# A change to a kernel

A Trainium2 kernel in Tile. Each change is traced through the code before it is run; then its result is given, and at the end why.

## The inputs

From the reference program:

~~~python
D_MODEL = 2048
BATCH = 1
SEQ = 256
DEPTH = 2
N_MIXERS = 2
N_RET_LAYERS = (DEPTH + 1) // 2
N_MLA_LAYERS = DEPTH // 2
EPS = 1e-6
ROPE_BASE = 10000.0
BLOCK = 128
RET_HEADS = 8
RET_DK = D_MODEL // RET_HEADS
RET_DV = 2 * RET_DK
RET_WIDTH = RET_HEADS * RET_DV
RET_QK = RET_HEADS * RET_DK
RET_IN = 2 * RET_QK + 2 * RET_WIDTH
MLA_HEADS = 16
MLA_NOPE = 128
MLA_ROPE = 64
MLA_V = 128
MLA_Q_RANK = 512
MLA_KV_RANK = 512
MLA_WIDTH = MLA_HEADS * MLA_V
MLA_IN = MLA_Q_RANK + MLA_KV_RANK + MLA_ROPE + MLA_WIDTH
DEPTH_2 = 1
HEAD_DIM = 64
A_HEADS = 8
A_WIDTH = A_HEADS * HEAD_DIM
CHUNK = 128
B_WIDTH = 768
CONV_WIDTH = 3
DILATION_PATTERNS = ((128, 1), (512, 4), (2048, 16))
C_HEADS_PER_PATTERN = 4
C_HEADS = C_HEADS_PER_PATTERN * len(DILATION_PATTERNS)
C_WIDTH = C_HEADS * HEAD_DIM
D_MIX = A_WIDTH + B_WIDTH + C_WIDTH
PROJ_SIZES = (A_WIDTH, A_WIDTH, B_WIDTH, B_WIDTH, B_WIDTH, C_WIDTH, C_WIDTH, C_WIDTH)
D_IN_PROJ = sum(PROJ_SIZES)
D_FF = 4 * D_MODEL
def setup_inputs(seed=0):
    out = dict(first_inputs(seed))
    for name, value in second_inputs(seed + 1).items():
        if name != "x":
            out[name + "_2"] = value
    return out
def setup_inputs(seed=0):
    import zlib
    import numpy as np
    out = dict(_drawn_inputs(seed))
    spreads = {}
    factors = {'ada_b': 4.454,
     'ret_gn_g': 4.329,
     'mla_q_norm_g': 8.0,
     'mla_kv_norm_g': 8.0,
     'attn_norm_2': 2.737,
     'q_norm_2': 41.705,
     'k_norm_2': 38.638,
     'mlp_norm_2': 11.439,
     'sgu_b_2': 4.865}
    for name, (base, spread) in spreads.items():
        noise = np.random.default_rng([zlib.crc32(name.encode()), seed]).standard_normal(out[name].shape)
        drawn = base * np.exp(spread * noise) if base else spread * noise
        out[name] = jnp.asarray(drawn.astype(out[name].dtype))
    for name, factor in factors.items():
        out[name] = (out[name] * factor).astype(out[name].dtype)
    return out
~~~

## The kernel

This version passes the check below. Parts that the changes do not touch are left out, as marked.

~~~python
import math
from collections import deque
from contextlib import ExitStack
import numpy as np
import concourse.bass as bass
import concourse.tile as tile
from concourse import mybir
from concourse._compat import with_exitstack
F32 = mybir.dt.float32
BF16 = mybir.dt.bfloat16
F32R = mybir.dt.float32r
I32 = mybir.dt.int32
AF = mybir.ActivationFunctionType
# ... lines 14 to 20 stand in the diff
MT = 2
KT = D // P
EPS = 1e-6
NEG = -1e30
RH, RDK, RDV = 8, 256, 512
MH, NOPE, ROPE, MV = 16, 128, 64, 128
MLA_SCALE = (NOPE + ROPE) ** -0.5
CH, HD = 12, 64
DFF = 4 * D
TWO_PI = 2.0 * math.pi
MAGIC = 12582912.0
def _pi_parts():
    parts, rest = [], TWO_PI
    for _ in range(3):
        m, e = math.frexp(rest)
        p = math.floor(m * 256.0) / 256.0 * 2.0**e
        parts.append(p)
        rest -= p
    parts.append(float(np.float32(rest)))
    return parts
@with_exitstack
def tile_model(ctx: ExitStack, tc: tile.TileContext, A: dict, out: bass.AP):
    nc = tc.nc
    V, SC, G, PE, SY = nc.vector, nc.scalar, nc.gpsimd, nc.tensor, nc.sync
    const = ctx.enter_context(tc.tile_pool(name="const", bufs=1))
    raws = ctx.enter_context(tc.tile_pool(name="raws", bufs=6))
    wspl = ctx.enter_context(tc.tile_pool(name="wspl", bufs=3))
# ... lines 48 to 54 stand in the diff
        return psA.tile([P, MT, 512], F32, name=name, tag="acc")
    def tp_tile(name):
        return psT.tile([P, 512], F32, name=name, tag="tp")
    def mm_tile(name):
        return psT.tile([P, 512], F32, name=name, tag="mm")
# ... lines 60 to 143 stand in the diff
        return f"{s}_{uid[0]}"
    last_pe = [None]
    def in_order(ins):
        if last_pe[0] is not None:
            tc.add_manual_dep(ins.ins, last_pe[0].name,
                              mybir.DependencyInfo(mybir.DependencyClass.NoSync, mybir.DependencyReason.DATA),
                              reason="in_order")
        last_pe[0] = ins.ins
        return ins
    bg = deque()
    def bg_step(n=1):
        for _ in range(n):
            if bg:
                bg.popleft()()
    def split(dst, src, scale=None, n=None):
        hi, lo = dst[:, 0], dst[:, 1]
        if scale is None:
            SC.activation(hi, src, AF.Copy)
            V.tensor_tensor(out=lo, in0=src, in1=hi.bitcast(F32), op=ALU.subtract)
        else:
            SC.activation(hi, src, AF.Copy, scale=scale)
            V.scalar_tensor_tensor(out=lo, in0=src, scalar=scale, in1=hi.bitcast(F32),
                                   op0=ALU.mult, op1=ALU.subtract)
# ... lines 167 to 170 left out
        f(PE.matmul(o, ah, bh, start=start, stop=False))
        f(PE.matmul(o, ah, bl, start=False, stop=False))
        f(PE.matmul(o, al, bh, start=False, stop=stop))
    def gemm(acc, lhs, pieces, kts, ncols, first, last, bgn=0, kstep=2):
        i, nk = 0, len(kts)
        while i < nk:
# ... lines 177 to 179 left out
            raw = raws.tile([P, kstep, ncols], F32, name=nm("raw"), tag="raw")
            c0 = 0
            for w, lo_c, hi_c in pieces:
                SY.dma_start(
                    raw[:, :g, c0:c0 + hi_c - lo_c],
                    w[kts[i] * P:(kts[i] + g) * P, lo_c:hi_c].rearrange("(k p) n -> p k n", p=P))
                c0 += hi_c - lo_c
            ws = wspl.tile([P, 2, kstep, ncols], F32R, name=nm("ws"), tag="ws")
            split(ws[:, :, :g], raw[:, :g])
            for j in range(g):
                t, q = lhs(kts[i + j])
                for mt in range(MT):
                    m = slice(mt * P, (mt + 1) * P)
                    mm3(acc[:, mt, :ncols], (t[:, 0, q, m], t[:, 1, q, m]), (ws[:, 0, j], ws[:, 1, j]),
                        first and i + j == 0, last and i + j == nk - 1, order=False)
            i += g
            if bgn:
                bg_step(bgn)
    def lhs_of(tiles):
        return lambda kt: (tiles[kt // 4], kt % 4)
# ... lines 200 to 254 stand in the diff
        V.tensor_reduce(out=t, in_=stt, axis=AX.X, op=ALU.add)
        r = small.tile([P, MT], F32, name=nm(name), tag=name, bufs=1)
        rstd_of(r, t, 1.0 / D)
        return r
    def transposeT(src, nblk, name):
        views = []
        for b0 in range(0, nblk, 2):
            ps = tp_tile(nm(name))
            n = min(2, nblk - b0)
            for b in range(n):
                for mt in range(MT):
                    in_order(PE.transpose(ps[:, b * S + mt * P:b * S + (mt + 1) * P], src(b0 + b, mt), ident))
# ... lines 267 to 288 stand in the diff
        for b0, nb, ps in transposeT(lambda b, mt: xs[n][:, mt, b * P:(b + 1) * P], 4, "tp_u"):
            for b in range(nb):
                q = b0 + b
                split(t[:, :, q], ps[:, b * S:(b + 1) * S], scale=col[:, n * 4 + q:n * 4 + q + 1])
        return t
# ... lines 294 to 297 left out
    w_in = A["ret_w_in"][0]
    QK = RH * RDK
    def ret_pieces(h, which):
        if which == "qk":
            return [(w_in, h * RDK, (h + 1) * RDK), (w_in, QK + h * RDK, QK + (h + 1) * RDK)]
# ... lines 303 to 321 stand in the diff
            acc = acc_tile(nm("accp"))
            gemm(acc, lhs_of(hT), ret_pieces(*cw), kts, 512, True, True, bgn=per)
            if gi == 0:
                if ci % 2 == 0:
                    pt = heap.tile([P, 2, MT, 512], F32, name=nm("part"), tag="T")
                part_tiles[cw] = pt[:, ci % 2]
                SC.activation(part_tiles[cw], acc, AF.Copy)
            else:
                V.tensor_tensor(out=part_tiles[cw], in0=acc, in1=part_tiles[cw], op=ALU.add)
            if not emitted and not bg:
                emitted = True
                mod_hT(0, x, r0, nxt, hT)
        if not emitted:
# ... lines 335 to 345 stand in the diff
        ro = work.tile([P, MT, 512], F32, name=nm("rope"), tag="rope")
        for mt in range(MT):
            t = work.tile([P, 512], F32, name=nm("rt"), tag="tmp")
            t4 = t.rearrange("p (a b f) -> p a b f", a=2, b=2)
            o4 = ro[:, mt].rearrange("p (a f) -> p a f", f=P)
            V.tensor_tensor(out=o4, in0=src[:, mt].rearrange("p (a f) -> p a f", f=P),
                            in1=cosT[:, mt].unsqueeze(1).to_broadcast([P, 4, P]), op=ALU.mult)
            V.tensor_tensor(out=t.rearrange("p (a f) -> p a f", f=P), in0=src[:, mt].rearrange("p (a f) -> p a f", f=P),
                            in1=sinT[:, mt].unsqueeze(1).to_broadcast([P, 4, P]), op=ALU.mult)
            r4 = ro[:, mt].rearrange("p (a b f) -> p a b f", a=2, b=2)
            for b in range(2):
                V.tensor_tensor(out=r4[:, :, b], in0=r4[:, :, b], in1=t4[:, :, 1 - b],
                                op=ALU.add if b else ALU.subtract)
        qk = work.tile([P, 2, 4, S], F32R, name=nm("qkT"), tag="qkT")
        for b0, n, ps in transposeT(lambda b, mt: ro[:, mt, b * P:(b + 1) * P], 4, "tp_qk"):
            split(qk[:, :, b0:b0 + 2].rearrange("p h b s -> p h (b s)"), ps)
# ... lines 362 to 368 stand in the diff
        for j in range(2):
            a = lambda m: (qk[:, 0, 2 + j, m * P:(m + 1) * P], qk[:, 1, 2 + j, m * P:(m + 1) * P])
            mm3(ps[:, 0:256], a(0), (qk[:, 0, j], qk[:, 1, j]), j == 0, j == 1)
        for j in range(2):
            a = lambda m: (qk[:, 0, 2 + j, m * P:(m + 1) * P], qk[:, 1, 2 + j, m * P:(m + 1) * P])
            mm3(ps[:, 256:384], a(1), (qk[:, 0, j, P:S], qk[:, 1, j, P:S]), j == 0, j == 1)
        sf = work.tile([P, 384], F32, name=nm("sf"), tag="sf", bufs=2)
        V.tensor_tensor(out=sf[:, 0:S], in0=ps[:, 0:S], in1=dec, op=ALU.mult)
        V.tensor_tensor(out=sf[:, S:384], in0=ps[:, S:384], in1=dec[:, 0:P], op=ALU.mult)
        ss = work.tile([P, 2, 384], F32R, name=nm("ss"), tag="ss", bufs=2)
        split(ss, sf)
        return ss
    def ret_v(h, src):
        v = work.tile([P, 2, MT, 512], F32R, name=nm("v"), tag="v")
        split(v, src)
# ... lines 384 to 407 left out
        for b0, nb, ps in transposeT(lambda b, mt: y[:, mt, b * P:(b + 1) * P], 4, "tp_y"):
# ... lines 409 to 412 left out
    def proj(pieces, tiles, ncols=512, bgn=0, kts=None):
        acc = acc_tile(nm("acc"))
        gemm(acc, lhs_of(tiles), pieces, kts or list(range(KT)), ncols, True, True, bgn=bgn)
        return acc
    bgc = [0]
    def ret_head_part(h):
        dec = load_decay(h)
# ... lines 420 to 424 left out
    def ret_stage(h, stage, bgn=1):
# ... lines 426 to 435 left out
    def out_chunk(w, tiles, n, kts, bgn=0, g=None):
        acc = proj([(w, n * 512, (n + 1) * 512)], tiles, bgn=bgn, kts=kts)
# ... lines 438 to 445 left out
    for h in range(NPH):
        ret_head_part(h)
        if h < 3:
            which = ("qk", "v", "g")[h]
            acc = proj(ret_pieces(NPH, which), hT, bgn=1)
            if h % 2 == 0:
                pt4 = heap.tile([P, 2, MT, 512], F32, name=nm("part"), tag="T")
            part_tiles[NPH, which] = pt4[:, h % 2]
            SC.activation(part_tiles[NPH, which], acc, AF.Copy)
    ret_head_part(NPH)
    for n in range(4):
        out_chunk(w_o, yT, n, list(range(0, 16)), bgn=1, g=gate[0, n])
# ... lines 458 to 460 left out
    st1_ = stat_tile("st1")
    for n in range(4):
        out_chunk(w_o, yT, n, list(range(16, 32)), bgn=1, g=gate[0, n])
        add_stat(st1_, n, x[n])
    while bg:
        bg_step()
    r1 = finish_rstd(st1_, "r1")
# ... lines 468 to 475 stand in the diff
    cmask = work.tile([P, S], F32, name="cmask", tag="D", bufs=3)
    G.dma_start(cmask, A["k_mask"][3])
    def latent(c0, gcol):
# ... lines 479 to 485 stand in the diff
        cn = work.tile([P, MT, 512], F32, name=nm("cn"), tag="y")
        for mt in range(MT):
            SC.activation(cn[:, mt], acc[:, mt], AF.Copy, scale=rs[:, mt:mt + 1])
        t = heap_T(nm("cT"))
        for b0, nb, ps in transposeT(lambda b, mt: cn[:, mt, b * P:(b + 1) * P], 4, "tp_c"):
            for b in range(nb):
                q = b0 + b
                split(t[:, :, q], ps[:, b * S:(b + 1) * S], scale=gcol[:, q:q + 1])
        return {0: t}
# ... lines 495 to 501 stand in the diff
        for b in range(2):
            V.tensor_tensor(out=d4[:, :, b], in0=s4[:, :, b],
                            in1=cos32[mt].unsqueeze(1).to_broadcast([P, nh, 32]), op=ALU.mult)
            V.tensor_tensor(out=t[:, :, b], in0=s4[:, :, 1 - b],
# ... lines 506 to 525 stand in the diff
    def probs_T(pr):
        ps = tp_tile(nm("tp_p"))
        for i in range(3):
            in_order(PE.transpose(ps[:, i * P:(i + 1) * P], pr[:, i * P:(i + 1) * P], ident))
        ss = work.tile([P, 2, 384], F32R, name=nm("pT"), tag="ss", bufs=2)
        split(ss, ps[:, :384])
        return ss
    def attn_v(o, n, ss, v0, v1):
        if n == 0:
            mm3(o, (ss[:, 0, 0:P], ss[:, 1, 0:P]), v0, True, True)
        else:
            mm3(o, (ss[:, 0, P:S], ss[:, 1, P:S]), v0, True, False)
# ... lines 538 to 544 stand in the diff
        for mt in range(MT):
            a3 = acc[:, mt, 0:384].rearrange("p (h d) -> p h d", h=2)
            SC.activation(qs[:, mt, 0:256].rearrange("p (h d) -> p h d", h=2), a3[:, :, 0:NOPE], AF.Copy)
            rope_small(qs[:, mt, 256:384].rearrange("p (h d) -> p h d", h=2), a3[:, :, NOPE:192], mt, 2)
        qT = work.tile([P, 2, 3, S], F32R, name=nm("qT"), tag="qkT")
        for b0, nb, ps in transposeT(lambda b, mt: qs[:, mt, b * P:(b + 1) * P], 3, "tp_q"):
            split(qT[:, :, b0:b0 + nb].rearrange("p h b s -> p h (b s)"), ps[:, :nb * S])
        acc = acc_tile(nm("acckv"))
        gemm(acc, lhs_of(ckvT), [(w_ukv, p * 512, (p + 1) * 512)], list(range(4)), 512, True, True, bgn=1)
        a4 = acc.rearrange("p m (h e d) -> p m h e d", h=2, e=2)
        ks = work.tile([P, MT, 2, P], F32, name=nm("ks"), tag="tmp")
        kv = work.tile([P, 2, 4, S], F32R, name=nm("kv"), tag="v")
        for mt in range(MT):
            SC.activation(ks[:, mt], a4[:, mt, :, 0], AF.Copy)
            split(kv[:, :, 2 + mt].rearrange("p s (h d) -> p s h d", h=2), a4[:, mt, :, 1])
        for b0, nb, ps in transposeT(lambda b, mt: ks[:, mt, b], 2, "tp_k"):
            split(kv[:, :, 0:2].rearrange("p h b s -> p h (b s)"), ps)
        rden = small.tile([P, 4], F32, name=nm("rden"), tag="rden", bufs=2)
# ... lines 563 to 565 left out
        for hh in range(2):
            rb = slice(hh * ROPE, (hh + 1) * ROPE)
            ps = mm_tile(nm("ps_sc"))
            for n, (a, b) in enumerate(SEG):
                w = b - a
                t = slice(n * P, (n + 1) * P)
                mm3(ps[:, a:b], (qT[:, 0, hh, t], qT[:, 1, hh, t]), (kv[:, 0, hh, :w], kv[:, 1, hh, :w]), True, False)
                mm3(ps[:, a:b], (qT[rb, 0, 2, t], qT[rb, 1, 2, t]), (krT[rb, 0, :w], krT[rb, 1, :w]), False, True)
            pr = work.tile([P, 384], F32, name=nm("pr"), tag="sf", bufs=2)
            ix = [2 * hh, 2 * hh + 1]
            softmax_rows(ps, cmask, SEG, MLA_SCALE, pr, mx[:, 2 * hh:2 * hh + 2],
                         [mx[:, i:i + 1] for i in ix], [den[:, i:i + 1] for i in ix])
            prs.append(pr)
        sss = [probs_T(pr) for pr in prs]
        o_ps = mm_tile(nm("ps_o"))
        for hh in range(2):
            vh = lambda m: (kv[:, 0, 2 + m, hh * P:(hh + 1) * P], kv[:, 1, 2 + m, hh * P:(hh + 1) * P])
            for n in range(MT):
                attn_v(o_ps[:, (n * 2 + hh) * P:(n * 2 + hh + 1) * P], n, sss[hh], vh(0), vh(1))
        V.reciprocal(rden, den)
# ... lines 586 to 594 stand in the diff
        t = yT[p // 2]
        ps = transposeT(lambda b, mt: og[:, mt, b], 2, "tp_o")[0][2]
# ... lines 597 to 612 stand in the diff
    sf2 = stat_tile("sf2")
    fgb = []
    uT = {}
    for n in range(4):
        out_chunk(A["mla_w_out"][0], yT, n, list(range(KT)), g=gate[1, n])
        fg = work.tile([P, 512], F32, name=nm("fgb"), tag="bc", bufs=4)
        G.dma_start(fg, A["final_norm_g"][n * 512:(n + 1) * 512].partition_broadcast(P))
        fgb.append(fg)
        add_stat(st2_, n, x[n])
        t = work.tile([P, MT, 512], F32, name=nm("xf"), tag="y")
        V.tensor_tensor(out=t, in0=x[n], in1=fg.unsqueeze(1).to_broadcast([P, MT, 512]), op=ALU.mult)
        add_stat(sf2, n, t)
        uT[n] = scaled_T(x, n, fag)
    r1 = finish_rstd(st2_, "r1b")
    tot = small.tile([P, MT], F32, name="totf", tag="tot", bufs=2)
    V.tensor_reduce(out=tot, in_=sf2, axis=AX.X, op=ALU.add)
    V.tensor_tensor(out=tot, in0=tot, in1=r1, op=ALU.mult)
    V.tensor_tensor(out=tot, in0=tot, in1=r1, op=ALU.mult)
# ... lines 631 to 633 left out
    V.tensor_tensor(out=rr, in0=r1, in1=r2, op=ALU.mult)
    def rows_scaled(dst, acc, ncols, func=AF.Copy, r=rr):
        for mt in range(MT):
            SC.activation(dst[:, mt], acc[:, mt, :ncols], func, scale=r[:, mt:mt + 1])
    w_in = A["w_in_2"][0]
    O_U, O_V, O_B, O_C, O_X, O_Q, O_K, O_VC = 0, 512, 1024, 1792, 2560, 3328, 4096, 4864
    masks = []
    for i in range(3):
        m_ = work.tile([P, S], F32, name=f"mask{i}", tag="D", bufs=3)
# ... lines 643 to 647 left out
    co = heap.tile([P, MT, CH, HD], F32, name="co", tag="T")
    def head_normT(acc, gcol, tag):
        qs = work.tile([P, MT, 384], F32, name=nm("qs2"), tag="rope")
        rows_scaled(qs, acc, 384)
        sq = work.tile([P, MT, 384], F32, name=nm("sq2"), tag="y")
        V.tensor_tensor(out=sq, in0=qs, in1=qs, op=ALU.mult)
        sm = small.tile([P, 12], F32, name=nm("sm"), tag="sm")
        V.tensor_reduce(out=sm, in_=sq.rearrange("p m (h d) -> p (m h) d", d=HD), axis=AX.X, op=ALU.add)
        rs = small.tile([P, 12], F32, name=nm("rs2"), tag="rs2")
        rstd_of(rs, sm, 1.0 / HD)
        q3 = qs.rearrange("p m (h d) -> p (m h) d", d=HD)
        V.tensor_tensor(out=q3, in0=q3, in1=rs.unsqueeze(2).to_broadcast([P, 12, HD]), op=ALU.mult)
        qT = work.tile([P, 2, 3, S], F32R, name=nm("qT2"), tag=tag)
        for b0, nb, ps in transposeT(lambda b, mt: qs[:, mt, b * P:(b + 1) * P], 3, "tp_q2"):
            split(qT[:, :, b0:b0 + nb].rearrange("p h b s -> p h (b s)"), ps[:, :nb * S], scale=gcol)
# ... lines 663 to 670 stand in the diff
            split(vv[:, :, mt], acc[:, mt, :384], scale=rr[:, mt:mt + 1])
        for b in range(3):
            prs = []
            for i in range(2):
                h = half * 6 + 2 * b + i
                rb = slice(i * HD, i * HD + HD)
                ps = mm_tile(nm("ps_s2"))
                for n, (a, e) in enumerate(SEG):
                    w = e - a
                    t = slice(n * P, (n + 1) * P)
                    mm3(ps[:, a:e], (qT[rb, 0, b, t], qT[rb, 1, b, t]), (kT[rb, 0, b, :w], kT[rb, 1, b, :w]), True, True)
                pr = work.tile([P, 384], F32, name=nm("pr2"), tag="sf", bufs=2)
                softmax_rows(ps, masks[h // 4], SEG, CSC, pr, cm[:, :, h], [cm[:, n, h:h + 1] for n in range(2)],
                             [cden[:, n, h:h + 1] for n in range(2)])
                prs.append(pr)
# ... lines 686 to 693 left out
            h0 = half * 6 + 2 * b
            SC.activation(co[:, :, h0:h0 + 2], o4, AF.Copy)
    mM = small.tile([P, MT, 4], F32, name="mM", tag="mM", bufs=1)
    V.tensor_tensor(out=mM, in0=cm[:, :, 0:4], in1=cm[:, :, 4:8], op=ALU.max)
    V.tensor_tensor(out=mM, in0=mM, in1=cm[:, :, 8:12], op=ALU.max)
    ce = small.tile([P, MT, CH], F32, name="ce", tag="ce", bufs=1)
    for p_ in range(3):
        V.tensor_tensor(out=ce[:, :, 4 * p_:4 * p_ + 4], in0=cm[:, :, 4 * p_:4 * p_ + 4], in1=mM, op=ALU.subtract)
    SC.activation(ce, ce, AF.Exp, scale=CSC)
    ct = small.tile([P, MT, CH], F32, name="ct", tag="ct", bufs=1)
    V.tensor_tensor(out=ct, in0=ce, in1=cden, op=ALU.mult)
    V.tensor_tensor(out=mM, in0=ct[:, :, 0:4], in1=ct[:, :, 4:8], op=ALU.add)
    V.tensor_tensor(out=mM, in0=mM, in1=ct[:, :, 8:12], op=ALU.add)
    V.reciprocal(mM, mM)
    for p_ in range(3):
        V.tensor_tensor(out=ce[:, :, 4 * p_:4 * p_ + 4], in0=ce[:, :, 4 * p_:4 * p_ + 4], in1=mM, op=ALU.mult)
    co3 = co.rearrange("p m h d -> p (m h) d")
    V.tensor_tensor(out=co3, in0=co3,
                    in1=ce.rearrange("p m h -> p (m h)").unsqueeze(2).to_broadcast([P, MT * CH, HD]), op=ALU.mult)
    yT = {}
    cof = co.rearrange("p m h d -> p m (h d)")
    KC = 10
    for b0, nb, ps in transposeT(lambda b, mt: cof[:, mt, b * P:(b + 1) * P], 6, "tp_yc"):
        for b in range(nb):
            kt = KC + b0 + b
            if kt // 4 not in yT:
                yT[kt // 4] = heap_T(nm("yT2"))
        kt = KC + b0
# ... lines 722 to 729 left out
        ps = tp_tile(nm("tp_sg"))
        for i in range(4):
            PE.transpose(ps[:, i * P:(i + 1) * P], sg[:, h4 * 4 + i], ident)
        V.tensor_tensor(out=sgf[:, h4 * 4:h4 * 4 + 4], in0=ps.rearrange("p (h i) -> p h i", h=4),
                        in1=tri.unsqueeze(1).to_broadcast([P, 4, P]), op=ALU.mult)
    split(sgT, sgf)
    acc = proj([(w_in, O_V, O_V + 512)], uT)
    av = work.tile([P, 2, MT, 512], F32R, name="av", tag="v")
    for mt in range(MT):
        split(av[:, :, mt], acc[:, mt], scale=rr[:, mt:mt + 1])
    acc = proj([(w_in, O_U, O_U + 512)], uT)
    au = work.tile([P, MT, 512], F32, name="au", tag="g", bufs=GB)
    rows_scaled(au, acc, 512)
    ya = work.tile([P, MT, 512], F32, name="ya", tag="y")
    for h4 in range(2):
        ps = mm_tile(nm("ps_sg"))
        for i in range(4):
            h = h4 * 4 + i
            o = ps[:, i * P:(i + 1) * P].rearrange("p (c d) -> p c d", c=2)
            mm3(o, (sgT[:, 0, h], sgT[:, 1, h]),
                (av[:, 0, :, h * HD:(h + 1) * HD], av[:, 1, :, h * HD:(h + 1) * HD]), True, True)
# ... lines 751 to 757 stand in the diff
        split(yT[0][:, :, b0:b0 + 2].rearrange("p h b s -> p h (b s)"), ps)
    yT[1] = heap_T("yTb")
    for half in range(2):
        c0 = half * 384
        cs_ = work.tile([P, MT, 384], F32, name=nm("cs"), tag="g", bufs=GB)
        rows_scaled(cs_, proj([(w_in, O_C + c0, O_C + c0 + 384)], uT, ncols=384), 384)
        acc = proj([(w_in, O_X + c0, O_X + c0 + 384)], uT, ncols=384)
        z = work.tile([P, MT, 384], F32, name=nm("z"), tag="rope")
        for mt in range(MT):
            V.scalar_tensor_tensor(out=z[:, mt], in0=acc[:, mt, :384], scalar=rr[:, mt:mt + 1], in1=cs_[:, mt],
                                   op0=ALU.mult, op1=ALU.mult)
        zT = work.tile([P, 3, S + 2], F32, name=nm("zT"), tag="v")
        V.memset(zT[:, :, 0:2], 0.0)
        for b0, nb, ps in transposeT(lambda b, mt: z[:, mt, b * P:(b + 1) * P], 3, "tp_z"):
# ... lines 772 to 778 stand in the diff
                                       op0=ALU.mult, op1=ALU.add)
        bs_ = work.tile([P, MT, 384], F32, name=nm("bsc"), tag="y")
        rows_scaled(bs_, proj([(w_in, O_B + c0, O_B + c0 + 384)], uT, ncols=384), 384)
        for b0, nb, ps in transposeT(lambda b, mt: bs_[:, mt, b * P:(b + 1) * P], 3, "tp_b"):
            V.tensor_tensor(out=cv[:, b0:b0 + nb], in0=ps[:, :nb * S].rearrange("p (b s) -> p b s", s=S),
                            in1=cv[:, b0:b0 + nb], op=ALU.mult)
        for b in range(3):
            kt = 4 + half * 3 + b
            split(yT[kt // 4][:, :, kt % 4], cv[:, b])
    for n in range(4):
        for mt in range(MT):
            V.scalar_tensor_tensor(out=x[n][:, mt], in0=x[n][:, mt], scalar=r1[:, mt:mt + 1], in1=fgb[n],
                                   op0=ALU.mult, op1=ALU.mult)
# ... lines 792 to 830 left out
def _constants():
# ... lines 832 to 834 left out
    freq = np.power(f(10000.0), -np.arange(0, 256, 2, dtype=f) / f(256)).astype(f)
# ... lines 836 to 842 left out
        same = (a - b) % (dil or 1) == 0
# ... lines 844 to 867 left out
~~~

## The check

Each version is built for the chip and then run in the instruction-level simulator with its race detector on. The run must end, and the outputs must be finite and agree with the reference within bounds. A version can fail by a data race, a semaphore race, a deadlock, NaN or inf, wrong values, a read of memory that it has not written, or a refusal by the build. The simulator fills memory that was never written with NaN and refuses most reads of bytes that still belong to an earlier tile. Tile gives a tile its slot at its first write; tiles of one tag take their slots in the order in which the code first writes them, while other ready work may be reordered; a deadlock over slots is found when the kernel is built.

## Change 1, to the kernel above

~~~diff
--- before.py
+++ after.py
@@ -14,7 +14,8 @@
 ALU = mybir.AluOpType
 AX = mybir.AxisListType
 GB = 2
-MLA_ORDER = ["g0", "p0", "g1", "p1", "p2", "g2", "p3", "p4", "g3", "p5", "p6", "p7"]
+GROUPS = [2, 2, 3, 4, 5]
+MLA_ORDER = ["g0", "p0", "g1", "p1", "p2", "g2", "p3", "p4", "g3", "p5", "g4", "p6", "p7"]
 P = 128
 D = 2048
 S = 256
@@ -48,7 +49,7 @@
     heap = ctx.enter_context(tc.tile_pool(name="heap", bufs=10))
     xpool = ctx.enter_context(tc.tile_pool(name="xpool", bufs=4))
     work = ctx.enter_context(tc.tile_pool(name="work", bufs=1))
-    small = ctx.enter_context(tc.tile_pool(name="small", bufs=2))
+    small = ctx.enter_context(tc.tile_pool(name="small", bufs=1))
     psA = ctx.enter_context(tc.tile_pool(name="psA", bufs=2, space=bass.MemoryType.PSUM))
     psT = ctx.enter_context(tc.tile_pool(name="psT", bufs=2, space=bass.MemoryType.PSUM))
     def acc_tile(name):
@@ -60,84 +61,38 @@
     def heap_T(name):
         return heap.tile([P, 2, 4, S], F32R, name=name, tag="T")
     ident = const.tile([P, P], F32, name="ident")
-    G.dma_start(ident, A["k_ident"])
-    ct_ = work.tile([16, P], F32, name="ct_", tag="sf", bufs=2)
-    SY.dma_start(ct_, A["c"].rearrange("o (r p) -> (o r) p", p=P))
-    st1 = work.tile([P, P], F32, name="st1", tag="v")
-    V.memset(st1[0:32], 0.0)
-    G.dma_start(st1[16:48], A["norm_g"].rearrange("l (r p) -> (l r) p", p=P))
-    G.dma_start(st1[48:80], A["ret_gn_g"].rearrange("l (r p) -> (l r) p", p=P))
-    G.dma_start(st1[80:96], A["final_norm_g"].rearrange("(r p) -> r p", p=P))
-    G.dma_start(st1[96:112], A["attn_norm_2"].rearrange("l (r p) -> (l r) p", p=P))
-    G.dma_start(st1[112:128], A["mlp_norm_2"].rearrange("l (r p) -> (l r) p", p=P))
-    st2 = work.tile([P, P], F32, name="st2", tag="D", bufs=3)
-    for l in range(2):
-        G.dma_start(st2[32 * l:32 * l + 32],
-                    A["ada_b"][l, 0:2 * D].rearrange("(r p) -> r p", p=P))
-    G.dma_start(st2[64:72], A["sgu_b_2"][0])
-    G.dma_start(st2[72:90], A["conv_w_2"][0].rearrange("i (r p) -> (i r) p", p=P))
-    for i in range(2):
-        G.dma_start(st2[90:91, HD * i:HD * i + HD], A["q_norm_2"])
-        G.dma_start(st2[91:92, HD * i:HD * i + HD], A["k_norm_2"])
-    G.dma_start(st2[92:96], A["mla_q_norm_g"][0].rearrange("(r p) -> r p", p=P))
-    G.dma_start(st2[96:100], A["mla_kv_norm_g"][0].rearrange("(r p) -> r p", p=P))
-    freq = work.tile([P, P], F32, name="freq", tag="qkT")
-    G.dma_start(freq, A["k_freq"].partition_broadcast(P))
-    posi = const.tile([P, MT], I32, name="posi")
-    for mt in range(MT):
-        G.dma_start(posi[:, mt:mt + 1],
-                    A["positions"][:, mt * P:(mt + 1) * P].rearrange("o p -> p o"))
+    cst = work.tile([16, P], F32, name="cst", tag="sf", bufs=2)
+    SY.dma_start(cst, A["c"].rearrange("o (r p) -> (o r) p", p=P))
+    SC.dma_start(ident, A["k_ident"])
     x = [xpool.tile([P, MT, 512], F32, name=f"x{n}", tag="x") for n in range(4)]
     for n in range(4):
         SY.dma_start(x[n], A["x"][0, :, n * 512:(n + 1) * 512].rearrange("(m p) d -> p m d", p=P))
+    st1 = work.tile([P, P], F32, name="st1", tag="v")
+    SC.dma_start(st1[0:32], A["norm_g"].rearrange("l (r p) -> (l r) p", p=P))
+    for l in range(2):
+        SC.dma_start(st1[32 + 32 * l:64 + 32 * l], A["ada_b"][l, 0:2 * D].rearrange("(r p) -> r p", p=P))
     ones = const.tile([P, P], F32, name="ones")
     V.memset(ones, 1.0)
     mhalf = const.tile([P, 32], F32, name="mhalf")
     V.memset(mhalf, -0.5)
     cact = const.tile([P, KT], F32, name="cact")
     tp = tp_tile("tp_c0")
-    PE.transpose(tp[:, 0:16], ct_, ident[0:16, 0:16])
+    PE.transpose(tp[:, 0:16], cst, ident[0:16, 0:16])
     SC.activation(cact, tp[:, 0:16], AF.Silu)
-    cols1 = const.tile([P, P], F32, name="cols1")
-    cols2 = const.tile([P, 100], F32, name="cols2")
+    cols1 = const.tile([P, 96], F32, name="cols1")
     tp = tp_tile("tp_cols")
-    PE.transpose(tp[:, 0:P], st1, ident)
-    V.tensor_copy(cols1, tp[:, 0:P])
-    tp = tp_tile("tp_cols2")
-    PE.transpose(tp[:, 0:100], st2[0:100], ident[0:100, 0:100])
-    V.tensor_copy(cols2, tp[:, 0:100])
-    ngc = [cols1[:, 16:32], cols1[:, 32:48]]
-    gnc = cols1[:, 48:80]
-    mgc = cols1[:, 112:128]
-    shb = [cols2[:, 0:16], cols2[:, 32:48]]
-    scb = [cols2[:, 16:32], cols2[:, 48:64]]
-    fag = const.tile([P, KT], F32, name="fag")
-    V.tensor_tensor(out=fag, in0=cols1[:, 80:96], in1=cols1[:, 96:112], op=ALU.mult)
+    PE.transpose(tp[:, 0:96], st1[0:96], ident[0:96, 0:96])
+    SC.activation(cols1, tp[:, 0:96], AF.Copy)
+    ngc = [cols1[:, 0:16], cols1[:, 16:32]]
+    shb = [cols1[:, 32:48], cols1[:, 64:80]]
+    scb = [cols1[:, 48:64], cols1[:, 80:96]]
     def rstd_of(dst, total, scale):
         n = dst.shape[-1] if len(dst.shape) == 2 else None
-        t = small.tile(list(total.shape), F32, name="rs_t", tag="rs_t", bufs=3)
+        t = small.tile(list(total.shape), F32, name="rs_t", tag="rs_t", bufs=2)
         V.tensor_scalar(out=t, in0=total, scalar1=scale, scalar2=EPS, op0=ALU.mult, op1=ALU.add)
         m = mhalf[:, 0:n] if n is not None else mhalf[:, 0:total.shape[1] * total.shape[2]].rearrange(
             "p (a b) -> p a b", a=total.shape[1])
         G.tensor_tensor(out=dst, in0=t, in1=m, op=ALU.pow)
-    cosT = const.tile([P, MT, P], F32, name="cosT")
-    sinT = const.tile([P, MT, P], F32, name="sinT")
-    posf = const.tile([P, MT], F32, name="posf")
-    V.tensor_copy(posf, posi)
-    ang = work.tile([P, MT, P], F32, name="ang", tag="g", bufs=GB)
-    rn = work.tile([P, MT, P], F32, name="rn", tag="rope")
-    for mt in range(MT):
-        V.tensor_scalar(out=ang[:, mt], in0=freq, scalar1=posf[:, mt:mt + 1], scalar2=None, op0=ALU.mult)
-    V.tensor_scalar(out=rn, in0=ang, scalar1=1.0 / TWO_PI, scalar2=MAGIC, op0=ALU.mult, op1=ALU.add)
-    V.tensor_scalar(out=rn, in0=rn, scalar1=MAGIC, scalar2=None, op0=ALU.subtract)
-    for p_ in _pi_parts():
-        V.scalar_tensor_tensor(out=ang, in0=rn, scalar=-p_, in1=ang, op0=ALU.mult, op1=ALU.add)
-    V.tensor_scalar(out=ang, in0=ang, scalar1=3.1415925, scalar2=-3.1415925, op0=ALU.min, op1=ALU.max)
-    SC.activation(sinT, ang, AF.Sin)
-    V.tensor_scalar(out=rn, in0=ang, scalar1=-1.0, scalar2=None, op0=ALU.mult)
-    V.tensor_tensor(out=rn, in0=rn, in1=ang, op=ALU.max)
-    V.tensor_scalar(out=rn, in0=rn, scalar1=-1.0, scalar2=math.pi / 2, op0=ALU.mult, op1=ALU.add)
-    SC.activation(cosT, rn, AF.Sin)
     uid = [0]
     def nm(s):
         uid[0] += 1
@@ -200,55 +155,60 @@
     Acol = [const.tile([P, KT], F32, name=f"Acol{l}") for l in range(2)]
     Bcol = [const.tile([P, KT], F32, name=f"Bcol{l}") for l in range(2)]
     gate = {}
-    def ada_items(l, part, c0, ncols):
-        kk = 1024 // ncols
+    def ada_items(src, shape, reduce):
+        size = math.prod(shape)
+        kk = max(1, 1024 // size)
         st = {}
+        def view(ap):
+            return ap.rearrange("p (a b) -> p a b", a=shape[0]) if len(shape) == 2 else ap
         def load(i):
             def f():
                 if i == 0:
-                    st["acc"] = work.tile([P, 512], F32, name=nm("aacc"), tag="aacc")
-                acc = st["acc"][:, :ncols]
-                raw = raws.tile([P, kk, ncols], F32, name=nm("araw"), tag="raw")
-                base = part * D + c0
-                SY.dma_start(raw, A["ada_w"][l, i * kk * P:(i + 1) * kk * P, base:base + ncols].rearrange(
-                    "(k p) n -> p k n", p=P))
+                    st["acc"] = work.tile([P, 1024], F32, name=nm("aacc"), tag="aacc")[:, :size]
+                raw = raws.tile([P, kk, size], F32, name=nm("araw"), tag="raw")
+                for j in range(kk):
+                    SY.dma_start(view(raw[:, j]), src(slice((i * kk + j) * P, (i * kk + j + 1) * P)))
                 for j in range(kk):
                     kt = i * kk + j
                     if kt == 0:
-                        V.tensor_scalar(out=acc, in0=raw[:, j], scalar1=cact[:, 0:1], scalar2=None, op0=ALU.mult)
+                        V.tensor_scalar(out=st["acc"], in0=raw[:, j], scalar1=cact[:, 0:1], scalar2=None,
+                                        op0=ALU.mult)
                     else:
-                        V.scalar_tensor_tensor(out=acc, in0=raw[:, j], scalar=cact[:, kt:kt + 1], in1=acc,
-                                               op0=ALU.mult, op1=ALU.add)
+                        V.scalar_tensor_tensor(out=st["acc"], in0=raw[:, j], scalar=cact[:, kt:kt + 1],
+                                               in1=st["acc"], op0=ALU.mult, op1=ALU.add)
             return f
-        def reduce_cols():
+        return [load(i) for i in range(KT // kk)] + [lambda: reduce(st["acc"])]
+    def mod_items(l, c0, ncols):
+        w = A["ada_w"][l][:, 0:2 * D].rearrange("k (s c) -> k s c", s=2)
+        n = ncols // P
+        def reduce(acc):
             ps = tp_tile(nm("tp_ada"))
-            n = ncols // P
-            for q in range(n):
-                PE.matmul(ps[:, q:q + 1], st["acc"][:, q * P:(q + 1) * P], ones[:, 0:1], start=True, stop=True)
-            k0 = c0 // P
-            ks = slice(k0, k0 + n)
-            if part == 0:
-                V.tensor_tensor(out=Bcol[l][:, ks], in0=ps[:, :n], in1=shb[l][:, ks], op=ALU.add)
-            else:
-                t = small.tile([P, 4], F32, name=nm("sct"), tag="sct")
-                V.tensor_tensor(out=t[:, :n], in0=ps[:, :n], in1=scb[l][:, ks], op=ALU.add)
-                V.scalar_tensor_tensor(out=Acol[l][:, ks], in0=t[:, :n], scalar=1.0, in1=ngc[l][:, ks],
-                                       op0=ALU.add, op1=ALU.mult)
-        def reduce_gate():
-            t = work.tile([P, 512], F32, name=nm("gate"), tag="bc", bufs=4)
-            G.dma_start(t, A["ada_b"][l, 2 * D + c0:2 * D + c0 + 512].partition_broadcast(P))
-            ps = tp_tile(nm("tp_gate"))
-            PE.matmul(ps, ones, st["acc"], start=True, stop=True)
-            V.tensor_tensor(out=t, in0=ps, in1=t, op=ALU.add)
-            gate[l, c0 // 512] = t
-        items = [load(i) for i in range(KT // kk)]
-        items.append(reduce_gate if part == 2 else reduce_cols)
-        return items
+            for q in range(2 * n):
+                PE.matmul(ps[:, q:q + 1], acc[:, q * P:(q + 1) * P], ones[:, 0:1], start=True, stop=True)
+            ks = slice(c0 // P, c0 // P + n)
+            t = small.tile([P, 4], F32, name=nm("sct"), tag="sct")
+            V.tensor_tensor(out=t[:, :n], in0=ps[:, n:2 * n], in1=scb[l][:, ks], op=ALU.add)
+            V.scalar_tensor_tensor(out=Acol[l][:, ks], in0=t[:, :n], scalar=1.0, in1=ngc[l][:, ks],
+                                   op0=ALU.add, op1=ALU.mult)
+            V.tensor_tensor(out=Bcol[l][:, ks], in0=ps[:, :n], in1=shb[l][:, ks], op=ALU.add)
+        return ada_items(lambda r: w[r, :, c0:c0 + ncols], (2, ncols), reduce)
+    def gate_items(l, c0, ncols):
+        w = A["ada_w"][l]
+        def reduce(acc):
+            for q in range(ncols // 512):
+                b = 2 * D + c0 + q * 512
+                t = work.tile([P, 512], F32, name=nm("gate"), tag="bc", bufs=4)
+                SY.dma_start(t, A["ada_b"][l, b:b + 512].partition_broadcast(P))
+                ps = tp_tile(nm("tp_gate"))
+                PE.matmul(ps, ones, acc[:, q * 512:(q + 1) * 512], start=True, stop=True)
+                V.tensor_tensor(out=t, in0=ps, in1=t, op=ALU.add)
+                gate[l, c0 // 512 + q] = t
+        return ada_items(lambda r: w[r, 2 * D + c0:2 * D + c0 + ncols], (ncols,), reduce)
     def stat_tile(name):
         return small.tile([P, MT, 4], F32, name=nm(name), tag="stat", bufs=2)
     def add_stat(stt, n, src):
         for mt in range(MT):
-            j = work.tile([P, 512], BF16, name=nm("junk"), tag="ht")
+            j = work.tile([P, 512], BF16, name=nm("junk"), tag="tmp")
             SC.activation(j, src[:, mt], AF.Square, accum_out=stt[:, mt, n:n + 1])
     def finish_rstd(stt, name):
         t = small.tile([P, MT], F32, name=nm("tot"), tag="tot", bufs=2)
@@ -267,22 +227,28 @@
             views.append((b0, n, ps))
         return views
     def mod_hT(l, xs, r, kts, tiles):
-        for k0 in range(kts[0], kts[-1] + 1, 2):
-            n = k0 // 4
-            if n not in tiles:
-                tiles[n] = heap_T(nm("hT"))
-            cs = (k0 % 4) * P
-            xn = work.tile([P, MT, S], F32, name=nm("xn"), tag="tmp")
-            for mt in range(MT):
-                V.tensor_scalar(out=xn[:, mt], in0=xs[n][:, mt, cs:cs + S], scalar1=r[:, mt:mt + 1],
-                                scalar2=None, op0=ALU.mult)
-            ps = transposeT(lambda b, mt: xn[:, mt, b * P:(b + 1) * P], 2, "tp_h")[0][2]
-            for b in range(2):
-                kt = k0 + b
-                q = kt % 4
-                src = ps[:, b * S:(b + 1) * S]
-                t = work.tile([P, S], F32, name=nm("ht"), tag="ht")
-                SC.activation(t, src, AF.Identity, scale=Acol[l][:, kt:kt + 1], bias=Bcol[l][:, kt:kt + 1])
+        xn = {}
+        for k0 in range(0, len(kts), 2):
+            pair = kts[k0:k0 + 2]
+            ps = tp_tile(nm("tp_h"))
+            for b, kt in enumerate(pair):
+                n, q = kt // 4, kt % 4
+                if n not in xn:
+                    cs = slice(q * P, min(4, q + len(kts) - k0 - b) * P)
+                    xn[n] = work.tile([P, MT, 512], F32, name=nm("xn"), tag="rope" if n % 2 else "y")
+                    for mt in range(MT):
+                        V.tensor_scalar(out=xn[n][:, mt, cs], in0=xs[n][:, mt, cs], scalar1=r[:, mt:mt + 1],
+                                        scalar2=None, op0=ALU.mult)
+                for mt in range(MT):
+                    in_order(PE.transpose(ps[:, b * S + mt * P:b * S + (mt + 1) * P],
+                                          xn[n][:, mt, q * P:(q + 1) * P], ident))
+            for b, kt in enumerate(pair):
+                n, q = kt // 4, kt % 4
+                if n not in tiles:
+                    tiles[n] = heap_T(nm("hT"))
+                t = work.tile([P, 384], F32, name=nm("ht"), tag="sf", bufs=2)[:, :S]
+                SC.activation(t, ps[:, b * S:(b + 1) * S], AF.Identity,
+                              scale=Acol[l][:, kt:kt + 1], bias=Bcol[l][:, kt:kt + 1])
                 split(tiles[n][:, :, q], t)
     def scaled_T(xs, n, col):
         t = heap_T(nm("uT"))
@@ -303,19 +269,28 @@
         b = 2 * QK + (RH * RDV if which == "g" else 0)
         return [(w_in, b + h * RDV, b + (h + 1) * RDV)]
     hT = {}
-    groups = [[0, 1], [2, 3], [4, 5, 6, 7], [8, 9, 10, 11], [12, 13, 14, 15]]
+    groups, k0 = [], 0
+    for n in GROUPS:
+        groups.append(list(range(k0, k0 + n)))
+        k0 += n
     NPH = 4
     part_chunks = [(h, w) for h in range(NPH) for w in ("qk", "v", "g")]
     part_tiles = {}
-    for item in ada_items(0, 1, 0, 256) + ada_items(0, 0, 0, 256):
+    def group_items(kts):
+        items, c0, n = [], kts[0] * P, len(kts) * P
+        while n:
+            m = n if n <= 512 else 256
+            items += mod_items(0, c0, m)
+            c0, n = c0 + m, n - m
+        return items
+    for item in group_items(groups[0]):
         item()
     mod_hT(0, x, r0, groups[0], hT)
     for gi, kts in enumerate(groups):
         nxt = groups[gi + 1] if gi + 1 < len(groups) else None
         if nxt:
-            nco = len(nxt) * P
-            bg.extend(ada_items(0, 1, nxt[0] * P, nco) + ada_items(0, 0, nxt[0] * P, nco))
-        steps = len(part_chunks) * len(kts) // 2
+            bg.extend(group_items(nxt))
+        steps = len(part_chunks) * -(-len(kts) // 2)
         per = -(-len(bg) * 4 // (steps * 3)) if nxt else 0
         emitted = nxt is None
         for ci, cw in enumerate(part_chunks):
@@ -335,11 +310,53 @@
             while bg:
                 bg_step()
             mod_hT(0, x, r0, nxt, hT)
+    st2 = work.tile([P, P], F32, name="st2", tag="v")
+    SC.dma_start(st2[0:32], A["ret_gn_g"].rearrange("l (r p) -> (l r) p", p=P))
+    SC.dma_start(st2[32:48], A["final_norm_g"].rearrange("(r p) -> r p", p=P))
+    SC.dma_start(st2[48:64], A["attn_norm_2"].rearrange("l (r p) -> (l r) p", p=P))
+    SC.dma_start(st2[64:80], A["mlp_norm_2"].rearrange("l (r p) -> (l r) p", p=P))
+    SC.dma_start(st2[80:88], A["sgu_b_2"][0])
+    SC.dma_start(st2[88:106], A["conv_w_2"][0].rearrange("i (r p) -> (i r) p", p=P))
+    for i in range(2):
+        SC.dma_start(st2[106:107, HD * i:HD * i + HD], A["q_norm_2"])
+        SC.dma_start(st2[107:108, HD * i:HD * i + HD], A["k_norm_2"])
+    SC.dma_start(st2[108:112], A["mla_q_norm_g"][0].rearrange("(r p) -> r p", p=P))
+    SC.dma_start(st2[112:116], A["mla_kv_norm_g"][0].rearrange("(r p) -> r p", p=P))
+    cols2 = const.tile([P, 116], F32, name="cols2")
+    tp = tp_tile("tp_cols2")
+    in_order(PE.transpose(tp[:, 0:116], st2[0:116], ident[0:116, 0:116]))
+    SC.activation(cols2, tp[:, 0:116], AF.Copy)
+    gnc, mgc = cols2[:, 0:32], cols2[:, 64:80]
+    fag = const.tile([P, KT], F32, name="fag")
+    V.tensor_tensor(out=fag, in0=cols2[:, 32:48], in1=cols2[:, 48:64], op=ALU.mult)
+    freq = work.tile([P, P], F32, name="freq", tag="qkT")
+    SC.dma_start(freq, A["k_freq"].partition_broadcast(P))
+    posi = const.tile([P, MT], I32, name="posi")
+    for mt in range(MT):
+        SC.dma_start(posi[:, mt:mt + 1],
+                     A["positions"][:, mt * P:(mt + 1) * P].rearrange("o p -> p o"))
+    cosT = const.tile([P, MT, P], F32, name="cosT")
+    sinT = const.tile([P, MT, P], F32, name="sinT")
+    posf = const.tile([P, MT], F32, name="posf")
+    V.tensor_copy(posf, posi)
+    ang = work.tile([P, MT, P], F32, name="ang", tag="g", bufs=GB)
+    rn = work.tile([P, MT, P], F32, name="rn", tag="rope")
+    for mt in range(MT):
+        V.tensor_scalar(out=ang[:, mt], in0=freq, scalar1=posf[:, mt:mt + 1], scalar2=None, op0=ALU.mult)
+    V.tensor_scalar(out=rn, in0=ang, scalar1=1.0 / TWO_PI, scalar2=MAGIC, op0=ALU.mult, op1=ALU.add)
+    V.tensor_scalar(out=rn, in0=rn, scalar1=MAGIC, scalar2=None, op0=ALU.subtract)
+    for p_ in _pi_parts():
+        V.scalar_tensor_tensor(out=ang, in0=rn, scalar=-p_, in1=ang, op0=ALU.mult, op1=ALU.add)
+    V.tensor_scalar(out=ang, in0=ang, scalar1=3.1415925, scalar2=-3.1415925, op0=ALU.min, op1=ALU.max)
+    SC.activation(sinT, ang, AF.Sin)
+    V.tensor_scalar(out=rn, in0=ang, scalar1=-1.0, scalar2=None, op0=ALU.mult)
+    V.tensor_tensor(out=rn, in0=rn, in1=ang, op=ALU.max)
+    V.tensor_scalar(out=rn, in0=rn, scalar1=-1.0, scalar2=math.pi / 2, op0=ALU.mult, op1=ALU.add)
+    SC.activation(cosT, rn, AF.Sin)
+    for c0 in range(0, D, 1024):
+        bg.extend(gate_items(0, c0, 1024))
     for c0 in range(0, D, 512):
-        bg.extend(ada_items(0, 2, c0, 512))
-    for c0 in range(0, D, 512):
-        bg.extend(ada_items(1, 1, c0, 512))
-        bg.extend(ada_items(1, 0, c0, 512))
+        bg.extend(mod_items(1, c0, 512))
     yT = {}
     st_h = {}
     def rope_qk(h, src):
@@ -362,7 +379,7 @@
         return qk
     def load_decay(h):
         dec = work.tile([P, S], F32, name=nm("dec"), tag="D", bufs=3)
-        G.dma_start(dec, A["k_decay"][h])
+        SY.dma_start(dec, A["k_decay"][h])
         return dec
     def ret_scores(h, qk, dec):
         ps = mm_tile(nm("ps_s"))
@@ -468,8 +485,8 @@
     hT = {}
     for n in range(4):
         mod_hT(1, x, r1, list(range(4 * n, 4 * n + 4)), hT)
-    for c0 in range(0, D, 512):
-        bg.extend(ada_items(1, 2, c0, 512))
+    for c0 in range(0, D, 1024):
+        bg.extend(gate_items(1, c0, 1024))
     w_in = A["mla_w_in"][0]
     w_uq = A["mla_w_uq"][0]
     w_ukv = A["mla_w_ukv"][0]
@@ -479,7 +496,7 @@
         acc = proj([(w_in, c0, c0 + 512)], hT, bgn=1)
         stt = small.tile([P, MT], F32, name=nm("lst"), tag="lst")
         for mt in range(MT):
-            j = work.tile([P, 512], BF16, name=nm("junk"), tag="ht")
+            j = work.tile([P, 512], BF16, name=nm("junk"), tag="tmp")
             SC.activation(j, acc[:, mt], AF.Square, accum_out=stt[:, mt:mt + 1])
         rs = small.tile([P, MT], F32, name=nm("lrs"), tag="lrs")
         rstd_of(rs, stt, 1.0 / 512)
@@ -495,7 +512,7 @@
     cos32 = [cosT[:, mt].rearrange("p (j q) -> p j q", q=4)[:, :, 0] for mt in range(MT)]
     sin32 = [sinT[:, mt].rearrange("p (j q) -> p j q", q=4)[:, :, 0] for mt in range(MT)]
     def rope_small(dst, src, mt, nh):
-        t = work.tile([P, 2, 2, 32], F32, name=nm("rs_"), tag="ht")
+        t = work.tile([P, 2, 2, 32], F32, name=nm("rs_"), tag="tmp")
         t = t[:, :nh]
         s4 = src.rearrange("p a (b f) -> p a b f", b=2)
         d4 = dst.rearrange("p a (b f) -> p a b f", b=2)
@@ -506,20 +523,13 @@
                             in1=sin32[mt].unsqueeze(1).to_broadcast([P, nh, 32]), op=ALU.mult)
         for b in range(2):
             V.tensor_tensor(out=d4[:, :, b], in0=d4[:, :, b], in1=t[:, :, b], op=ALU.add if b else ALU.subtract)
-    cqT = latent(0, cols2[:, 92:96])
-    ckvT = latent(512, cols2[:, 96:100])
-    acc = proj([(w_in, 1024, 1088)], hT, ncols=64, bgn=1)
-    kr = work.tile([P, MT, P], F32, name="kr", tag="tmp")
-    for mt in range(MT):
-        rope_small(kr[:, mt, 0:ROPE].unsqueeze(1), acc[:, mt, 0:ROPE].unsqueeze(1), mt, 1)
-        V.tensor_copy(kr[:, mt, ROPE:P], kr[:, mt, 0:ROPE])
-    krT = heap.tile([P, 2, S], F32R, name="krT", tag="T")
-    split(krT, transposeT(lambda b, mt: kr[:, mt], 1, "tp_kr")[0][2][:, :S])
+    cqT = latent(0, cols2[:, 108:112])
+    ckvT = latent(512, cols2[:, 112:116])
     def softmax_rows(ps, mask, segs, scale, pr, m_all, m_out, den_out):
         for i, (a, b) in enumerate(segs):
             V.tensor_tensor_reduce(out=pr[:, a:b], in0=ps[:, a:b], in1=mask[:, S - (b - a):S], scale=1.0, scalar=-3.0e38,
                                    op0=ALU.add, op1=ALU.max, accum_out=m_out[i])
-        nb = small.tile([P, 2], F32, name=nm("nb"), tag="nb", bufs=4)
+        nb = small.tile([P, 2], F32, name=nm("nb"), tag="nb", bufs=2)
         V.tensor_scalar(out=nb, in0=m_all, scalar1=-scale, scalar2=None, op0=ALU.mult)
         for i, (a, b) in enumerate(segs):
             SC.activation(pr[:, a:b], pr[:, a:b], AF.Exp, scale=scale, bias=nb[:, i:i + 1], accum_out=den_out[i])
@@ -538,7 +548,7 @@
             mm3(o, (ss[:, 0, S:384], ss[:, 1, S:384]), v1, False, True)
     SEG = [(0, P), (P, 384)]
     yT = {}
-    def mla_pair(p, g):
+    def mla_pair(p):
         acc = acc_tile(nm("accq"))
         gemm(acc, lhs_of(cqT), [(w_uq, p * 384, (p + 1) * 384)], list(range(4)), 384, True, True, bgn=1)
         qs = work.tile([P, MT, 384], F32, name=nm("qs"), tag="rope")
@@ -586,9 +596,8 @@
         og = work.tile([P, MT, 2, P], F32, name=nm("og"), tag="y")
         for n in range(MT):
             for hh in range(2):
-                c = ((2 * p + hh) % 4) * P
                 V.scalar_tensor_tensor(out=og[:, n, hh], in0=o_ps[:, (n * 2 + hh) * P:(n * 2 + hh + 1) * P],
-                                       scalar=rden[:, 2 * hh + n:2 * hh + n + 1], in1=g[:, n, c:c + P],
+                                       scalar=rden[:, 2 * hh + n:2 * hh + n + 1], in1=gs[2 * p + hh][:, n],
                                        op0=ALU.mult, op1=ALU.mult)
         if p % 2 == 0:
             yT[p // 2] = heap_T(nm("yT1"))
@@ -597,16 +606,29 @@
         q0 = 2 * (p % 2)
         split(t[:, :, q0:q0 + 2].rearrange("p h b s -> p h (b s)"), ps)
     gs = {}
-    def g_chunk(gch):
-        acc = proj([(w_in, 1088 + gch * 512, 1088 + (gch + 1) * 512)], hT, bgn=1)
+    krT = heap.tile([P, 2, S], F32R, name="krT", tag="T")
+    G_HEADS = [3, 4, 3, 3, 3]
+    def g_chunk(i):
+        h0, n = sum(G_HEADS[:i]), G_HEADS[i] * MV
+        k = ROPE if i == 0 else 0
+        c0 = 1088 + h0 * MV - k
+        acc = proj([(w_in, c0, c0 + k + n)], hT, ncols=k + n, bgn=1)
         g = work.tile([P, MT, 512], F32, name=nm("mg"), tag="g", bufs=GB)
-        SC.activation(g, acc, AF.Silu)
-        gs[gch] = g
+        if k:
+            kr = work.tile([P, MT, P], F32, name="kr", tag="tmp")
+            for mt in range(MT):
+                rope_small(kr[:, mt, 0:ROPE].unsqueeze(1), acc[:, mt, 0:ROPE].unsqueeze(1), mt, 1)
+                V.tensor_copy(kr[:, mt, ROPE:P], kr[:, mt, 0:ROPE])
+        SC.activation(g[:, :, :n], acc[:, :, k:k + n], AF.Silu)
+        if k:
+            split(krT, transposeT(lambda b, mt: kr[:, mt], 1, "tp_kr")[0][2][:, :S])
+        for h in range(G_HEADS[i]):
+            gs[h0 + h] = g[:, :, h * MV:(h + 1) * MV]
     for step in MLA_ORDER:
         if step[0] == "g":
             g_chunk(int(step[1]))
         else:
-            mla_pair(int(step[1]), gs[int(step[1]) // 2])
+            mla_pair(int(step[1]))
     while bg:
         bg_step()
     st2_ = stat_tile("st2")
@@ -663,8 +685,8 @@
         return qT
     for half in range(2):
         c0 = half * 384
-        qT = head_normT(proj([(w_in, O_Q + c0, O_Q + c0 + 384)], uT, ncols=384), cols2[:, 90:91], "qkT")
-        kT = head_normT(proj([(w_in, O_K + c0, O_K + c0 + 384)], uT, ncols=384), cols2[:, 91:92], "v")
+        qT = head_normT(proj([(w_in, O_Q + c0, O_Q + c0 + 384)], uT, ncols=384), cols2[:, 106:107], "qkT")
+        kT = head_normT(proj([(w_in, O_K + c0, O_K + c0 + 384)], uT, ncols=384), cols2[:, 107:108], "v")
         acc = proj([(w_in, O_VC + c0, O_VC + c0 + 384)], uT, ncols=384)
         vv = heap.tile([P, 2, MT, 384], F32R, name=nm("vv"), tag="T")
         for mt in range(MT):
@@ -751,7 +773,7 @@
         for i in range(4):
             h = h4 * 4 + i
             o = ps[:, i * P:(i + 1) * P].rearrange("p (c d) -> p c d", c=2)
-            V.scalar_tensor_tensor(out=ya[:, :, h * HD:(h + 1) * HD], in0=o, scalar=cols2[:, 64 + h:65 + h],
+            V.scalar_tensor_tensor(out=ya[:, :, h * HD:(h + 1) * HD], in0=o, scalar=cols2[:, 80 + h:81 + h],
                                    in1=au[:, :, h * HD:(h + 1) * HD], op0=ALU.add, op1=ALU.mult)
     yT[0] = heap_T("yTa")
     for b0, nb, ps in transposeT(lambda b, mt: ya[:, mt, b * P:(b + 1) * P], 4, "tp_ya"):
@@ -772,7 +794,7 @@
             SC.activation(zT[:, b0:b0 + nb, 2:S + 2], ps[:, :nb * S].rearrange("p (b s) -> p b s", s=S), AF.Copy)
         cv = work.tile([P, 3, S], F32, name=nm("cv"), tag="qkT")
         for b in range(3):
-            w_ = lambda i: cols2[:, 72 + 6 * i + 3 * half + b:73 + 6 * i + 3 * half + b]
+            w_ = lambda i: cols2[:, 88 + 6 * i + 3 * half + b:89 + 6 * i + 3 * half + b]
             V.tensor_scalar(out=cv[:, b], in0=zT[:, b, 0:S], scalar1=w_(0), scalar2=None, op0=ALU.mult)
             for i in (1, 2):
                 V.scalar_tensor_tensor(out=cv[:, b], in0=zT[:, b, i:S + i], scalar=w_(i), in1=cv[:, b],
~~~

### Trace

1. The hunks in order.
 - `GROUPS`, `MLA_ORDER`: uneven k-groups, and a fifth gate chunk `g4`.
 - `small` pool: default `bufs` 2 to 1; `rs_t` 3 to 2.
 - Setup: `st1` now has 96 rows, `cols1` 96 columns; constants move to `st2`/`cols2` after the group loop; DMAs go from `G` to `SC`.
 - `ada_items` is split into `mod_items` and `gate_items`; tag `aacc` becomes 1024 wide.
 - `add_stat` and `latent`: `junk` moves from tag `ht` to `tmp`.
 - `mod_hT`: `xn` moves to tags `rope`/`y`, `ht` to `sf`, with pairs that may cross a tile.
 - Group loop: `group_items`, rounded-up `steps`.
 - `load_decay` uses `SY`; `gate_items(1, ...)` replaces the old gate loads.
 - `rope_small`: temporary `t` moves from tag `ht` to `tmp`.
 - `kr`/`krT` move into `g_chunk(0)`; `nb` 4 to 2; gates are indexed per head through `G_HEADS`.
 - Column indices into `cols2` are renumbered.

2. Setup rows. `st1[0:32]` takes `norm_g`. Then `st1[32 + 32 * l:64 + 32 * l]` fills 32 to 64 and 64 to 96. The transpose reads `st1[0:96]`, so each row has a writer. Columns: norm at 0 and 16, shift at 32 and 64, scale at 48 and 80, which matches shift rows before scale rows in `ada_b`.

3. `st2` rows: 0:32, 32:48, 48:64, 64:80, 80:88, 88:106, 106, 107, 108:112, 112:116. The two halves of rows 106 and 107 are written by the loop over `i`. The read is `st2[0:116]`. Users include `cols2[:, 80 + h:81 + h]`, `88 + 6 * i + 3 * half + b` up to 105, 106, 107, 108:112, 112:116. All agree with the rows written.

4. Modulation pieces. The groups are 0-1, 2-3, 4-6, 7-10, 11-15. For 640 columns `group_items` gives 256 then 384. With `ncols` = 384, `size` = 768, `kk` = 1, and `raw` is 3072 bytes. With 512, `size` = 1024 and 4096 bytes, equal to the `gemm` raw tile of 2 x 512 floats. `kk` = 2 at 256. In `reduce`, `q` runs over 2n columns: the first n are shift and the rest scale, as `(s c)` orders them. `t` is four wide and n is at most 4. The sums cover 16 k-tiles for each `kk`. Correct.

5. `mod_hT`, last group: kt 11 has n = 2, q = 3, so `cs` = 3P to 4P in tag `y`. kt 12 has n = 3, q = 0, b = 1, so the end is min(4, 0+5-0-1) = 4 and `cs` covers 0 to 4P in tag `rope`. For 7-10: kt 8 has end 3, covering 8, 9, 10. For 4-6 the last pair is a single tile and only `ps[:, 0:S]` is read. Does a read reach unwritten `xn`? No: every transposed block lies inside `cs`.

6. Space: `aacc` grows by 2048 bytes, tag `ht` (1024 bytes) disappears, `cols1` falls by 128, `cols2` rises by 64, and the small tags shrink. Growth is under 1 KiB; the total cannot be formed from the printed lines.

7. Gates per head. `G_HEADS` sums to 16. The chunks hold heads 0-2, 3-6, 7-9, 10-12, 13-15. Tag `g` has two slots. `g2` takes the slot of `g0`, last read in p1 (head 2), before it. `g3` replaces `g1`, last read in p3 (head 6). `g4` replaces `g2`, last read in p4 (head 9). p6 reads heads 12 and 13, from `g3` and `g4`. Each pair is preceded by its chunks. Chunk 0 is 64 + 384 = 448 columns from 1024, chunk 1 is 512 from 1088 + 384; both fit the 512-column accumulator.

8. Heap tag `T`, ten slots: four `hT`, `cqT`, `ckvT`, `krT`, and `yT` at p0, p2, p4 make ten. The eleventh, at p6, comes after `g4`, the last reader of `hT`. That closes.

9. Tag `tmp` in the `work` pool. The pool is `tile_pool(name="work", bufs=1)`, and none of the printed `tmp` tiles passes `bufs`, so there is one slot. In `g_chunk(0)`: `kr = work.tile([P, MT, P], F32, name="kr", tag="tmp")`, followed by `rope_small(kr[:, mt, 0:ROPE].unsqueeze(1), ...)`. Inside, the changed line is `t = work.tile([P, 2, 2, 32], F32, name=nm("rs_"), tag="tmp")`. Can both live in the one slot?

10. Run mt = 0. The first instruction writes `out=d4[:, :, b]` with b = 0, a view of `kr`, so `kr` gets the slot. The next writes `out=t[:, :, b]`, the first write of `t`, which needs a `tmp` slot. The slot is held by `kr` until its last accessor. The accessors of `kr` still to come include `V.tensor_tensor(out=d4[:, :, b], in0=d4[:, :, b], in1=t[:, :, b], ...)`, which reads `t`; `V.tensor_copy(kr[:, mt, ROPE:P], ...)`; the mt = 1 round; and the transposes feeding `krT`. So `t` waits for `kr`, and `kr` cannot finish without `t`.

11. Could reordering free it? Tiles of one tag are first written in code order, and `kr` comes first. If `t` were placed first, its adds would need `kr` written, and the cycle would remain. The old code had `t` in `ht` and `kr` in `tmp`, two different slots.

12. The same new tag elsewhere. In `mla_pair`, `rope_small` writes into `qs`, tag `rope`; `ks` takes `tmp` only after both calls. `junk` in `add_stat` and `latent` is written and finished in one instruction, and no live `tmp` tile encloses those calls in the printed lines. Only the `kr` block nests two `tmp` tiles.

13. Ranking. The cycle over the single `tmp` slot holds on every schedule and needs no data; the build would find it while placing slots. No illegal operand or unwritten read turned up in the places traced that would be met before it. The forecast is a deadlock found at build, in the `kr` rotation of the first gate chunk.

Verdict before the run: it deadlocks (chance of passing: 3 in 100).

### Result

The version deadlocked.

~~~text
DeadlockException: Deadlock detected!
Tile mask2_10159 (needed by I-10160, InstDMACopy from kernel.py::665) is waiting for a slot of tag 'D' of pool 'work' (bufs=3); all of that tag's slots are held by cmask_6639, mask0_10155, mask1_10157.
Tile fgb_1603_9592 (needed by I-9593, InstDMACopy from kernel.py::641) is waiting for a slot of tag 'bc' of pool 'work' (bufs=4); all of that tag's slots are held by gate_1185_7045, gate_1187_7050, gate_1273_7555, gate_1275_7560.
Tile rs__1212_7198 (needed by I-7200, InstTensorTensor from kernel.py::522) is waiting for a slot of tag 'tmp' of pool 'work' (bufs=1); all of that tag's slots are held by kr_7197.
Tile acckv_1228_7291 (needed by I-7297, InstMatmult from kernel.py::126) is waiting for a slot of tag 'acc' of pool 'psA' (bufs=2); all of that tag's slots are held by acc_1182_7027, accq_1215_7220.
Tile ws_1260_7460 (needed by I-7461, InstActivation from kernel.py::116) is waiting for a slot of tag 'ws' of pool 'wspl' (bufs=3); all of that tag's slots are held by ws_1230_7294, ws_1233_7314, ws_1257_7440.
Tile raw_1279_7582 (needed by I-7583, InstDMACopy from kernel.py::138) is waiting for a slot of tag 'raw' of pool 'raws' (bufs=6); all of that tag's slots are held by raw_1259_7458, raw_1262_7478, raw_1265_7498, raw_1268_7518, raw_1271_7538, raw_1277_7565.
If the tiles on a line above must be live at the same time, raise bufs= for their tag or give some of them another tag.
  line 886, in kernel: with tile.TileContext(nc) as tc:
~~~

## Trying a fix

Steps 9 and 10 found this fault: `rs__1212_7198` waits for the one `tmp` slot, held by `kr_7197`. The other waits follow from the stall. A repair must separate the two tiles; `sf` has two idle, larger slots there. No other printed place nests `tmp` tiles.

~~~diff
--- before.py
+++ after.py
@@ -513,5 +513,5 @@
     sin32 = [sinT[:, mt].rearrange("p (j q) -> p j q", q=4)[:, :, 0] for mt in range(MT)]
     def rope_small(dst, src, mt, nh):
-        t = work.tile([P, 2, 2, 32], F32, name=nm("rs_"), tag="tmp")
+        t = work.tile([P, 2, 2, 32], F32, name=nm("rs_"), tag="sf", bufs=2)
         t = t[:, :nh]
         s4 = src.rearrange("p a (b f) -> p a b f", b=2)
~~~

With `rs_` in `sf`, `kr` can finish and release `tmp`. In `mla_pair` both calls of `rope_small` come before the two `pr` tiles, so no `sf` cycle arises. The 512-byte temporary fits the 1536-byte slots, so that tag does not grow. The remaining risk is a fault hidden behind the deadlock: the space total, or a left-out user of `small` now limited to one slot. Both look unlikely. Chance of passing: 86 in 100.

The patched version passed the check.

The run confirms the cause and the patch cures the fault for the check; the patched version was not run on a chip. The other waits and both forecast risks cleared too, though no run tested another hunk alone. The patch gives up nothing of the change except that `t` now shares slots with `pr`, so the next pair's temporary may wait for them. Giving `kr` tag `rope`, idle there, is another place to mend, not tried.

## Why change 1 failed

The rule that decides the case is that a tile keeps its slot until its last accessor, so a tag must have as many slots as it has tiles that must be live at once. It comes from the way Tile releases a tile only after all its accessors, from the slot rules given with the check and from `tile_pool(name="work", bufs=1)`. Before the change the helper's temporary had tag `ht`, separate from the tag of its caller's tile, and this protected these lines.

On a chip. The build stops while the instructions are being ordered, so no program exists and nothing reaches a chip.

The trace in hindsight. Steps 9 to 11 decided it, and they hold.

Step 8 holds on a recount: 4 + 2 + 1 + 3 = 10 tiles at p4, and the eleventh comes at p6 after `g4`.

Step 6 formed no total, as left-out lines prevent it. The patched version passed with the uneven groups, gate chunks and renumbered columns of steps 2 to 8 in place, so the check found no fault in them together.

To carry over. When a temporary inside a helper is moved to another pool tag, check each caller for a tile of that tag that is already written and still to be accessed, and compare the number that must be live at once with that tag's `bufs`.
